# A change to a kernel

A Trainium2 kernel in Tile. Each change is traced through the code before it is run; then its result is given, and at the end why.

## The inputs

From the reference program:

~~~python
D_MODEL = 1024
BATCH = 1
SEQ = 512
DEPTH = 2
CHUNK = 64
N_A = max(1, DEPTH // 2)
N_B = DEPTH - N_A
GDN_HEADS = 8
GDN_HEAD_DIM = 128
GDN_WIDTH = GDN_HEADS * GDN_HEAD_DIM
CONV_WIDTH = 4
SB_HEADS = 16
SB_HEAD_DIM = 64
SB_WIDTH = SB_HEADS * SB_HEAD_DIM
Q_BLOCK = 128
EPS = 1e-6
DEPTH_2 = 1
ATT_HEADS = 16
ATT_KV_HEADS = 2
ATT_HEAD_DIM = 64
WINDOW = 128
ROPE_DIM = ATT_HEAD_DIM // 4
ROPE_THETA = 500000.0
ML_HEADS = 8
ML_QK_DIM = 64
ML_V_DIM = 128
ML_CHUNK = 64
GATE_CAP = 15.0
PEER_HEADS = 8
PEER_KEY_DIM = 128
N_KEYS = 128
N_EXPERTS = N_KEYS * N_KEYS
PEER_TOPK = 16
PEER_TOKEN_BLOCK = 128
ATT_Q_W = ATT_HEADS * ATT_HEAD_DIM
ATT_KV_W = ATT_KV_HEADS * ATT_HEAD_DIM
ML_QK_W = ML_HEADS * ML_QK_DIM
ML_V_W = ML_HEADS * ML_V_DIM
IN_SPLITS = (ATT_Q_W, ATT_KV_W, ATT_KV_W, ML_QK_W, ML_QK_W, ML_V_W, ML_HEADS, ML_HEADS, ML_V_W, D_MODEL, D_MODEL)
IN_WIDTH = ATT_Q_W + 2 * ATT_KV_W + 2 * ML_QK_W + 2 * ML_V_W + 2 * ML_HEADS + 2 * D_MODEL
def setup_inputs(seed=0):
    out = dict(first_inputs(seed))
    for name, value in second_inputs(seed + 1).items():
        if name != "x":
            out[name + "_2"] = value
    return out
def setup_inputs(seed=0):
    import zlib
    import numpy as np
    out = dict(_drawn_inputs(seed))
    spreads = {}
    factors = {'norm_g': 3.134,
     'o_gain_a': 4.105,
     'kv_norm_g': 5.047,
     'b_ada_kv': 3.674,
     'k_gain': 8.0,
     'q_gain_b': 8.0,
     'ml_i_bias_2': 64.0,
     'q_norm_gain_2': 37.782,
     'k_norm_gain_2': 33.661,
     'attn_sinks_2': 64.0,
     'ml_out_norm_gain_2': 30.4,
     'norm1_gain_2': 2.878,
     'norm2_gain_2': 8.0}
    for name, (base, spread) in spreads.items():
        noise = np.random.default_rng([zlib.crc32(name.encode()), seed]).standard_normal(out[name].shape)
        drawn = base * np.exp(spread * noise) if base else spread * noise
        out[name] = __import__('jax').numpy.asarray(drawn.astype(out[name].dtype))
    for name, factor in factors.items():
        out[name] = (out[name] * factor).astype(out[name].dtype)
    return out
~~~

## The kernel

This version passes the check below. Parts that the changes do not touch are left out, as marked.

~~~python
import math
from contextlib import ExitStack, contextmanager
import numpy as np
import concourse.bass as bass
import concourse.tile as tile
from concourse import mybir
from concourse._compat import with_exitstack
F32 = mybir.dt.float32
F32R = mybir.dt.float32r
I32 = mybir.dt.int32
U32 = mybir.dt.uint32
BF16 = mybir.dt.bfloat16
AF = mybir.ActivationFunctionType
ALU = mybir.AluOpType
AX = mybir.AxisListType
P = 128
T = 512
D = 1024
KC = D // P
NT = T // P
EPS = 1e-6
NEG = -float(2.0 ** 100)
# ... lines 23 to 28 stand in the diff
        self._dump = dump
        self.const = ctx.enter_context(tc.tile_pool(name="const", bufs=1))
        self.xp = ctx.enter_context(tc.tile_pool(name="xp", bufs=1))
        self.psst = ExitStack()
        self.ps = self.psst.enter_context(tc.tile_pool(name="ps", bufs=2, space=bass.MemoryType.PSUM))
# ... lines 34 to 41 left out
    def ring(self, blocks, raw, split, part=KC):
# ... lines 43 to 47 left out
    def pj(self):
# ... lines 49 to 53 left out
        return self.ps.tile([P, 512], F32, tag="pj", name=f"pj{self.uid}")
    def psum(self, stack, **bufs):
        self.uid += 1
        self.pp = stack.enter_context(self.tc.tile_pool(name=f"pp{self.uid}", bufs=1, space=bass.MemoryType.PSUM))
        self.pbufs = bufs
        self.tag = next(iter(bufs))
    def pg(self, tag=None):
        self.uid += 1
        tag = tag or self.tag
        return self.pp.tile([P, 512], F32, tag=tag, name=f"{tag}{self.uid}", bufs=self.pbufs[tag])
# ... lines 64 to 75 left out
    def split(self, h, l, src, ea=None, eb=None):
        nc = self.nc
        if ea is None:
            nc.scalar.activation(h, src, AF.Copy)
        else:
            ea.tensor_copy(h, src)
        return (eb or nc.vector).tensor_tensor(l, src, h.bitcast(F32), op=ALU.subtract)
    def mm3(self, out, lh, ll, rh, rl, start, stop):
        mm = self.nc.tensor.matmul
        mm(out, lh, rh, start=start, stop=False)
        mm(out, lh, rl, start=False, stop=False)
        mm(out, ll, rh, start=False, stop=stop)
# ... lines 88 to 91 left out
    def rsqrt(self, pool, src, shape, scale, name, bufs=None):
        nc = self.nc
        n = math.prod(shape)
        v = pool.tile([P, n], F32, tag=f"rv{n}", name=f"rv_{name}", **({} if bufs is None else {"bufs": bufs}))
# ... lines 96 to 98 left out
    def rows_of(self, cols, psum=None):
# ... lines 100 to 109 left out
        self.ident, self.ones, sel = self.load_const(const, ("id", "one", "sel"))
        self.selr = const.tile([P, 16], F32R, name="selr")
        nc.vector.tensor_copy(self.selr, sel[:, :16])
    def col(self, name, i=0, n=None):
        o, w = COLS[name]
        if n is None:
            return self.cols[:, o:o + w]
        return self.cols[:, o + i:o + i + n]
# ... lines 118 to 128 left out
    def ada(self, pool, w, j, bias, out, off=False):
        nc = self.nc
        self.uid += 1
        raw = pool.tile([P, D], F32, tag="ada", name=f"ada{self.uid}")
# ... lines 133 to 140 left out
    def rstd(self, pool, xT, name, psum=None):
# ... lines 142 to 165 left out
        n = pool.tile([P, T], F32, tag=tag, name=f"n_{name}{k}", **({} if bufs is None else {"bufs": bufs}))
# ... lines 167 to 173 left out
    def in_order(self):
        tc, bb = self.tc, self.nc.cur_bb.bb
        n = len(bb.instructions)
        yield
        last = None
        for i in list(bb.instructions)[n:]:
            if i.engine == mybir.EngineType.PE:
                if last is not None:
                    tc.add_manual_dep(i, last.name, mybir.DependencyInfo(
                        mybir.DependencyClass.NoSync, mybir.DependencyReason.DATA), reason="in_order")
                last = i
    def wtile(self, w, j0, n=2, ks=slice(0, KC)):
# ... lines 186 to 189 left out
            raw = self.wr.tile([P, KC, P], F32, tag="raw", name=f"wr{self.uid}_{j}")
# ... lines 191 to 193 left out
        def at(k):
            f = k // self.part
            if f not in parts:
                fs = slice(max(f * self.part, ks.start), min((f + 1) * self.part, ks.stop))
                wh = self.ws.tile([P, self.blocks, self.part, P], F32R, tag="wh", name=f"wh{self.uid}")
                wl = self.ws.tile([P, self.blocks, self.part, P], F32R, tag="wl", name=f"wl{self.uid}")
                o = slice(fs.start - f * self.part, fs.stop - f * self.part)
                for j, raw in enumerate(raws):
                    self.split(wh[:, j, o], wl[:, j, o], raw[:, fs], eb=nc.gpsimd if self.uid % 9 else nc.vector)
                parts[f] = wh, wl
            wh, wl = parts[f]
# ... lines 205 to 210 stand in the diff
            at = self.wtile(w, j0 + g, n, ks)
            if self.part == KC:
                for k in range(ks.start, ks.stop):
                    at(k)
            for j in range(n):
                p = self.pj()
# ... lines 217 to 224 stand in the diff
            at = self.wtile(w, j0 + g, n)
            for i2 in range(0, NT, 2):
                p = self.pj()[:, :2 * n * P].rearrange("p (i c) -> p i c", i=2)
                for i in range(2):
# ... lines 229 to 235 stand in the diff
        for i in range(NT):
            for k in range(KC):
                self.mm3(p[:, i * 16:(i + 1) * 16], H[:, k, i * P:(i + 1) * P], L[:, k, i * P:(i + 1) * P],
                         w16[0][:, k], w16[1][:, k], k == 0, k == KC - 1)
        cb(p[:, :NT * 16].rearrange("p (i c) -> p i c", i=NT))
    def residual(self, w, act, gate, x_in, x_out, scratch=None, parts=(slice(0, KC),)):
        nc = self.nc
        held = {}
        def cb(j, p, first, last):
            src = x_in(j) if first else held.pop(j)
            out = x_out[:, j] if last else src
            if gate is None:
                nc.vector.tensor_tensor(out, src, p, op=ALU.add)
            else:
                nc.vector.scalar_tensor_tensor(out, p, gate[:, j:j + 1], src, op0=ALU.mult, op1=ALU.add)
            held[j] = out
            if last:
                held["sq"] = self.square(out, src if scratch is None else scratch(j), held.get("sq"), nc.vector)
        for ks in parts:
# ... lines 255 to 264 left out
_layout_cols([("norm_g", 16), ("b_ada", 48), ("kv_norm_g", 8), ("b_ada_kv", 16),
              ("conv_w", 96), ("o_gain", 1), ("k_gain", 1), ("q_gain", 1),
# ... lines 267 to 277 stand in the diff
    S1, S2, S3, R1 = (3, 4), (6, 2), (3, 4), 3
    def gdn(self):
# ... lines 280 to 284 left out
        with ExitStack() as st:
            self.ring(1, self.RAW, self.SB_, self.PART)
            self.psum(st, n=2, v0=1, v1=1, s0=1, s1=1)
            hp = st.enter_context(tc.tile_pool(name="g_h", bufs=1))
            rw = st.enter_context(tc.tile_pool(name="g_rows", bufs=1))
# ... lines 290 to 296 left out
            rt = rts.enter_context(tc.tile_pool(name="g_rt", bufs=1))
            with tc.tile_pool(name="g_t", bufs=2) as tmp, tc.tile_pool(name="g_ada0", bufs=self.A0) as ap0:
# ... lines 299 to 309 left out
                for k in range(KC):
# ... lines 311 to 321 left out
                    for cb, (p, raw) in first.items():
                        if k % 2 == 0:
                            parts[cb] = [tmp.tile([P, 2, P], F32R, tag=f"w0{s}", name=f"w0{s}{cb}_{k}", bufs=self.WB) for s in "hl"]
# ... lines 325 to 334 left out
            G, beta, beg, kd, t1, t2, rm = (rt.tile([8, T], F32, name=f"r_{n}") for n in ("G", "beta", "beg", "kd", "t1", "t2", "rm"))
# ... lines 336 to 359 left out
            gcol = rw.tile([P, 4, NT, 8], F32, name="gcol")
            nc.vector.tensor_copy(gcol, pc[:, :4 * NT * 8].rearrange("p (q i h) -> p q i h", q=4, i=NT))
            rr = rw.tile([P, T], F32R, name="rr")
# ... lines 363 to 447 left out
    def gdn_head(self, hd, h, q, k, v, z, gcol, rows, oT):
        nc = self.nc
        dcm, strm, lvs, lv0t = self.masks
        mm = nc.tensor.matmul
# ... lines 452 to 489 left out
        nc.gpsimd.tensor_tensor(B, A, strm.unsqueeze(1).to_broadcast([P, NT, P]), op=ALU.mult)
        for i2 in range(0, NT, 2):
# ... lines 492 to 508 left out
        nc.vector.tensor_tensor(vb, v4(p), rk.unsqueeze(2).to_broadcast([P, NT, P]), op=ALU.mult)
# ... lines 510 to 516 left out
        X, XT = new(f"X{v}", [NT, P], 2), new(f"XT{v}", [NT, P])
        nc.gpsimd.tensor_tensor(X, B, bc(lv0t), op=ALU.mult)
        nc.gpsimd.tensor_tensor(XT, Ls, bc(lvs[0]), op=ALU.mult)
        nc.vector.tensor_tensor(X, bc(self.ident), X, op=ALU.subtract)
        nc.vector.tensor_tensor(XT, bc(self.ident), XT, op=ALU.subtract)
        for lv in range(1, 6):
            Lm = new(f"Lm{v}", [NT, P])
            nc.gpsimd.tensor_tensor(Lm, Ls, bc(lvs[lv]), op=ALU.mult)
            if lv > 1:
# ... lines 526 to 528 left out
                XT = new(f"XT{v}", [NT, P])
# ... lines 530 to 540 left out
            X = X2
# ... lines 542 to 555 left out
        for c in range(T // 64):
            i, b = divmod(c, 2)
            pr, qr = slice(b * 64, b * 64 + 64), slice(64 - b * 64, 128 - b * 64)
# ... lines 559 to 577 left out
        for _ in range(2):
# ... lines 579 to 581 left out
        nc.gpsimd.tensor_tensor(o, o, r.unsqueeze(2).to_broadcast([P, NT, P]), op=ALU.mult)
# ... lines 583 to 586 left out
class Sb(Gdn):
    def headnorm(self, pool, name, gain, out, after=None, swap=None):
        nc = self.nc
        xs = {}
        def cb(g, n, i2, p):
            w = 2 * n
            x = pool.tile([P, T], F32, tag="nsq", name=f"nsq_{name}{g}_{i2}", bufs=3)[:, :w * 128]
            x = x.rearrange("p (i a b) -> p i a b", i=2, b=64)
            pv = p.rearrange("p i (a b) -> p i a b", b=64)
            nc.scalar.activation(x, pv, AF.Square)
            ss = pool.tile([P, 2, w], F32, tag=f"nss{w}", name=f"nss_{name}{g}_{i2}")
            nc.vector.tensor_reduce(ss, x, axis=AX.X, op=ALU.add)
            r = self.rsqrt(pool, ss.rearrange("p i a -> p (i a)"), [2 * w], 1.0 / 64, f"{name}{g}_{i2}")
            r = r.rearrange("p (i a) -> p i a", i=2).unsqueeze(3).to_broadcast([P, 2, w, 64])
            nc.vector.tensor_tensor(x, pv, r, op=ALU.mult)
# ... lines 602 to 609 stand in the diff
                    for t2 in range(0, NT, 2):
                        src = xs[t2][:, :, 2 * j:2 * j + 2]
                        if which:
                            sw = pool.tile([P, 2, 2, 64], F32, tag="nsw", name=f"nsw_{name}{g}_{t2}")
                            for e in range(2):
                                nc.gpsimd.tensor_copy(sw[:, :, e], src[:, :, 1 - e])
                            src = sw
                        for i in range(2):
                            t0 = (t2 + i) * P
                            nc.tensor.transpose(pT[:, t0:t0 + P], src[:, i].rearrange("p a b -> p (a b)"), self.ident)
                    nc.scalar.activation(swap if which else out(g + j), pT, AF.Copy, scale=gain)
        return cb
    def sb(self, x1):
        nc, tc, a = self.nc, self.tc, self.a
        with ExitStack() as st:
# ... lines 625 to 628 left out
            kv = st.enter_context(tc.tile_pool(name="s_kv", bufs=1))
            wk = st.enter_context(tc.tile_pool(name="s_wk", bufs=2))
            big = lambda tag, name: hp.tile([P, KC, T], F32R, tag=tag, name=name)
            kH, kL, hH, hL = big("kH", "kH"), big("kL", "kL"), big("hH1", "hH1"), big("hL1", "hL1")
            idr, sbm, nui = self.load_const(kv, ("id", "sbm", "nui"), F32R)
# ... lines 634 to 637 left out
            sk, sc = kv.tile([P, KC], F32, name="sck"), kv.tile([P, KC], F32, name="sc1")
            nc.vector.scalar_tensor_tensor(sk, self.modk[:, 8:16], 1.0, self.col("kv_norm_g"), op0=ALU.add, op1=ALU.mult)
            nc.vector.scalar_tensor_tensor(sc, self.mod1[:, 8:16], 1.0, self.col("norm_g", 8, 8), op0=ALU.add, op1=ALU.mult)
            qg = kv.tile([P, 1], F32, name="qg8")
            nc.vector.tensor_scalar(qg, self.col("q_gain"), 0.125, None, op0=ALU.mult)
            self.spare = self.SPARE_SB.split()
            self.modnorm(wk, x1, r, sk, self.modk[:, :8], kH, kL, "lk", "q1", 4)
            self.modnorm(wk, x1, r, sc, self.mod1[:, :8], hH, hL, "l1", "q1", 4)
            kT = kv.tile([P, KC, T], F32, name="kT")
# ... lines 647 to 653 stand in the diff
                t = z[j] = wk.tile([P, T], F32, tag="z1", name=f"z1_{j}", bufs=3)
                nc.vector.tensor_scalar(t, p, -80.0, None, op0=ALU.max)
                nc.scalar.activation(t, t, AF.Exp, scale=-1.0)
                nc.scalar.activation(t, t, AF.Ln, bias=1.0)
                nc.scalar.activation(t, t, AF.Exp, scale=-1.0)
                nc.vector.tensor_tensor(t, t, p, op=ALU.mult)
            q = {}
            def query(j):
                q[j] = wk.tile([P, T], F32, tag="q1", name=f"q1_{j}", bufs=4)
                return q[j]
            for j2 in range(0, 8, 2):
                self.proj_tok(a["w_in_b"], j2, 2, (hH, hL), self.headnorm(wk, f"q{j2}", qg, lambda j: query(j2 + j)))
                self.proj_T(a["w_in_b"], 8 + j2, 2, (hH, hL), lambda j, p: silu_z(j2 + j, p))
                for j in (j2, j2 + 1):
                    po = self.sb_pair(wk, j, kT[:, j], q[j], v, idr, sbm, nui, nones)
# ... lines 669 to 674 left out
    def sb_pair(self, wk, j, kT, qT, v, idr, sbm, nui, nones):
        nc = self.nc
        mm = nc.tensor.matmul
# ... lines 678 to 700 left out
        for n in names:
            e = int(n[1])
            for b in {"a": (0,), "b": (1, 3), "c": (2,)}[n[0]]:
                for b2 in range(b, NT):
                    m = nui if b2 == b else nones
                    R = reg(bank, e, b)[:, (b2 - b) * P:]
                    for s in (sH, sL):
                        mm(R, m, reg(s, e, b2), start=False, stop=True, skip_group_check=True)
            wt[n] = wk.tile([P, bank[n].shape[1]], F32, tag="spc" if n[0] == "c" else "sp", name=f"wt{n}_{j}",
                            bufs=2 if n[0] == "c" else self.SP)
            nc.scalar.activation(wt[n], bank[n], AF.Exp)
        po = self.pg()
        with self.in_order():
            for b in range(NT):
                for e in range(2):
                    h = 2 * j + e
                    mm(po[half[e], b * P:], v[:, b, h * 64:(h + 1) * 64], reg(wt, e, b), start=b == 0, stop=b == NT - 1)
        return po
# ... lines 719 to 725 stand in the diff
        pi = pool.tile([P, NT], I32, name="pos_i")
        nc.sync.dma_start(pi, self.a["pos"])
# ... lines 728 to 730 left out
        nc.vector.tensor_tensor(ang, pf.unsqueeze(2).to_broadcast([P, NT, 8]),
                                self.col("invf").unsqueeze(1).to_broadcast([P, NT, 8]), op=ALU.mult)
# ... lines 733 to 749 left out
    def rope(self, pool, cos, sin, gain, w):
        nc = self.nc
        def after(x, i2):
            g = gain.unsqueeze(1).unsqueeze(1).to_broadcast([P, 2, w, 64])
            nc.gpsimd.tensor_tensor(x, x, g, op=ALU.mult)
            c = cos[:, i2:i2 + 2].unsqueeze(2).to_broadcast([P, 2, w, 8])
            s = sin[:, i2:i2 + 2].unsqueeze(2).to_broadcast([P, 2, w, 8])
            t = pool.tile([P, 4, 2, w, 8], F32, tag=f"rope{w}", name="rope_t")
            x1, x2 = x[:, :, :, 0:8], x[:, :, :, 8:16]
            for k, (u, v) in enumerate(((x1, c), (x2, s), (x2, c), (x1, s))):
                nc.vector.tensor_tensor(t[:, k], u, v, op=ALU.mult)
# ... lines 761 to 824 stand in the diff
        nc.sync.dma_start(w16[0], a["w16_in"])
        self.split(w16[1], w16[2], w16[0])
        p = self.pg()
# ... lines 828 to 830 left out
        rt = rw
        rest = [rows[:8, k] for k in range(KC)]
        row = lambda n, w=T: rest.pop() if w == T else rt.tile([8, w], F32, name=f"m_{n}")
        bias = rt.tile([8, 2], F32, name="m_bias")
# ... lines 835 to 837 left out
        nc.scalar.activation(av, pi, AF.Tanh, bias=bias[:, 0:1], scale=1.0 / 15)
        nc.scalar.activation(f, pf, AF.Tanh, bias=bias[:, 1:2], scale=1.0 / 15)
        nc.vector.tensor_scalar(f, f, 15.0, None, op0=ALU.mult)
        nc.scalar.activation(t, f, AF.Abs)
        nc.scalar.activation(t, t, AF.Exp, scale=-1.0)
        nc.scalar.activation(t, t, AF.Ln, bias=1.0)
# ... lines 844 to 869 left out
        nc.scalar.activation(b, b, AF.Exp, scale=-2.0)
# ... lines 871 to 876 left out
        gcol = rw.tile([P, 3, NT, 8], F32, name="mcol")
        nc.vector.tensor_copy(gcol, pc[:, :3 * NT * 8].rearrange("p (q i h) -> p q i h", q=3, i=NT))
        rr = rw.tile([P, T], F32R, name="mrr")
# ... lines 880 to 882 left out
        selp = rw.tile([P, 4, 2, 64], F32R, name="selp")
# ... lines 884 to 886 left out
    def mlstm_pair(self, wk, j, qT, kT, mv, gcol, rr, selp, dcm, mo, hH, hL):
        nc = self.nc
        mm = nc.tensor.matmul
# ... lines 890 to 894 left out
        for e in range(2):
            pr = slice(e * 64, e * 64 + 64)
# ... lines 897 to 906 left out
        PT, W = {}, {}
# ... lines 908 to 916 left out
        with self.in_order():
            for i in range(NT):
                for e in range(2):
                    pr = slice(e * 64, e * 64 + 64)
# ... lines 921 to 925 left out
        at = lambda i, e: num[(2 * i + e) // 3][:, (2 * i + e) % 3]
# ... lines 927 to 946 left out
        d2, ss = new("md2", [NT, 2]), new("mss", [NT, 2])
        o = new("mo_t", [2 * NT, P], 1)
        for g in range(0, 2 * NT, 3):
            n = min(3, 2 * NT - g)
            nc.scalar.activation(d2.rearrange("p i e -> p (i e)")[:, g:g + n], num[g // 3][:, :n, P], AF.Square)
            for k in range(g, g + n):
                nc.scalar.activation(o[:, k], num[g // 3][:, k - g, :P], AF.Square,
                                     accum_out=ss.rearrange("p i e -> p (i e)")[:, k:k + 1])
        nc.vector.tensor_tensor(d2, d2, gcol[:, 2, :, 2 * j:2 * j + 2], op=ALU.max)
        nc.vector.tensor_scalar(d2, d2, EPS, None, op0=ALU.mult)
        nc.vector.scalar_tensor_tensor(d2, ss, 1.0 / 128, d2, op0=ALU.mult, op1=ALU.add)
        d2 = d2.rearrange("p i e -> p (i e)")
# ... lines 959 to 970 left out
    def second(self, x):
        nc, tc, a = self.nc, self.tc, self.a
        w = a["w_in"]
        with ExitStack() as st:
# ... lines 975 to 979 left out
            mix = big("mix", "mix", F32)
            aH, aL = big("aH", "aH"), big("aL", "aL")
            dcm, = self.load_const(ct, ("dcm",))
            rw = st.enter_context(tc.tile_pool(name="m_rw", bufs=1))
            self.ring(2, 2, *self.S2)
            qk = st.enter_context(tc.tile_pool(name="m_qk", bufs=2))
            t = {}
            def mqk(j2):
# ... lines 988 to 995 stand in the diff
                wk = s1.enter_context(tc.tile_pool(name="c_wk", bufs=2))
                c1 = s1.enter_context(tc.tile_pool(name="c_c1", bufs=1))
                idr, wp, wc = self.load_const(c1, ("id", "wp", "wc"), F32R)
                wmask = c1.tile([P, 2, 2 * P], F32R, name="wmask")
                nc.vector.memset(wmask[:, 0, :P].bitcast(F32), NEG)
                nc.vector.tensor_copy(wmask[:, 1, :P], wp.bitcast(F32))
                for i in range(2):
                    nc.vector.tensor_copy(wmask[:, i, P:], wc.bitcast(F32))
                wmask = [wmask[:, i] for i in range(2)]
                cos, sin = self.rope_tables(c1)
                r = self.rstd(wk, x, "l2")
                self.spare = self.SPARE_2.split()
                self.modnorm(wk, x, r, self.col("norm1"), None, hH, hL, "l2", "qT", 4)
                kT, kTs = c1.tile([P, T], F32, name="kT2"), c1.tile([P, T], F32, name="kTs2")
# ... lines 1010 to 1041 stand in the diff
                self.mlgh = rw.tile([P, 8], F32, name="mlgh")
                nc.vector.tensor_scalar(self.mlgh, self.col("ml_gain"), 0.5, None, op0=ALU.mult)
                wk = s2.enter_context(tc.tile_pool(name="m_wk", bufs=2))
                gp = s2.enter_context(tc.tile_pool(name="c_g", bufs=8))
                self.proj_T(a["w_branch_attn"], 0, 8, (aH, aL),
                            lambda j, p: nc.vector.tensor_tensor(mix[:, j], mix[:, j], p, op=ALU.mult))
                mH, mL = big("aH", "mH"), big("aL", "mL")
# ... lines 1049 to 1053 left out
                g, todo = {}, list(range(KC))
                def space(j):
                    g[j] = gp.tile([P, T], F32, tag="gate", name=f"gate{j}")
# ... lines 1057 to 1071 stand in the diff
                    nc.gpsimd.tensor_tensor(mix[:, j], mix[:, j], g[j], op=ALU.add)
                self.proj_T(a["w_branch_mlstm"], 0, 8, (mH, mL), branch)
            self.dump("mix", mix)
            xH, xL = big("hH2", "xH"), big("hL2", "xL")
            for k in range(KC):
                self.split(xH[:, k], xL[:, k], mix[:, k])
            self.residual(a["w_out"], (xH, xL), None, lambda j: x[:, j], x, lambda j: mix[:, j])
            self.dump("x3", x)
        return x
class Peer(Second):
    NH, K = 8, 16
# ... lines 1083 to 1088 left out
    def peer(self, x, out, dense, sparse):
        nc, tc, a = self.nc, self.tc, self.a
        NH, K = self.NH, self.K
        ND = len(dense)
        N = ND * P
        i0, = sparse
        with ExitStack() as st:
            self.ring(2, 3, *self.S3)
            c = st.enter_context(tc.tile_pool(name="p_c", bufs=1))
            dram = st.enter_context(tc.tile_pool(name="p_dram", bufs=1, space=bass.MemoryType.DRAM))
# ... lines 1099 to 1113 stand in the diff
            with tc.tile_pool(name="p_t", bufs=2) as tmp:
                r = self.rstd(tmp, x, "l3")
                self.spare = self.SPARE_P.split()
                for k in range(KC):
                    n = tmp.tile([P, T], F32, tag="n", name=f"n_l3{k}")
                    nc.vector.scalar_tensor_tensor(n, x[:, k], self.col("norm2", k, 1), r, op0=ALU.mult, op1=ALU.mult)
                    self.split(nH[:, k], nL[:, k], n, eb=nc.gpsimd if k % 2 else nc.vector)
                    nc.tensor.transpose(xn[:, k * P:(k + 1) * P], n[:, i0 * P:(i0 + 1) * P], self.ident)
                self.proj_T(a["peer_w_query"], 0, 8, (nH, nL), lambda j, p: nc.scalar.copy(qT[:, j], p))
# ... lines 1123 to 1127 left out
            wk = s1.enter_context(tc.tile_pool(name="p_wk", bufs=1))
            wait = dram.tile([P, P, N], F32, name="wait")
            self.filled, self.share, self.due, self.dve = 0, 0.0, 0.0, 0.0
            self.gs, self.came = [], []
            def fill(share):
# ... lines 1133 to 1145 left out
            self.fill = fill
            gate, d1, d2 = self.peer_pick(wk, i0, qT, keys, small)
            g0 = c.tile([P, NH * K], F32, name="gate0")
            nc.gpsimd.tensor_copy(g0, gate)
            idx = c.tile([P, NH * K], I32, name="idx0")
            nc.vector.scalar_tensor_tensor(d1, d1, float(P), d2, op0=ALU.mult, op1=ALU.add)
            nc.vector.tensor_copy(idx, d1)
            n = NH * K
            self.gs = [(name, s) for name in ("down", "up") for s in range(n)]
            self.idx, self.gate0, self.xn, self.act0 = idx, g0, xn, c.tile([P, n], F32, name="act0")
# ... lines 1156 to 1162 stand in the diff
                self.gathered(*self.came.pop(0))
            s1.close()
            sx.close()
            self.psst.close()
            self.combine(st, x, dense, i0, G, out, wait)
# ... lines 1168 to 1175 left out
    def peer_pick(self, wk, i, qT, keys, small):
        nc = self.nc
        NH, K = self.NH, self.K
        new = lambda tag, shape, dt=F32, bufs=1: wk.tile([P] + shape, dt, tag=tag, name=f"{tag}_{i}", bufs=bufs)
        ts, ti = new("ts", [NH, 2, K], bufs=2), new("ti", [NH, 2, K], U32)
        for h4 in range(0, NH, 4):
            for p in range(2):
                pr = slice(p * 64, p * 64 + 64)
# ... lines 1184 to 1201 left out
        gate = new("gate", [NH, K], bufs=2)
        nc.vector.tensor_tensor(gate, best, best[:, :, 0:1].to_broadcast([P, NH, K]), op=ALU.subtract)
        nc.scalar.activation(gate, gate, AF.Exp)
        sm = new("gsum", [NH])
        nc.vector.tensor_reduce(sm, gate, axis=AX.X, op=ALU.add)
        nc.vector.reciprocal(sm, sm)
        nc.vector.tensor_tensor(gate, gate, sm.unsqueeze(2).to_broadcast([P, NH, K]), op=ALU.mult)
# ... lines 1209 to 1224 left out
        for half in range(2):
            hot = new("hot", [NH, K, K], BF16)
            nc.vector.tensor_tensor(hot.rearrange("p h k c -> p (h k) c"),
                                    place[:, half].rearrange("p h k -> p (h k)").unsqueeze(2).to_broadcast([P, NH * K, K]),
                                    small.unsqueeze(1).to_broadcast([P, NH * K, K]), op=ALU.is_equal)
            nc.vector.tensor_tensor(hot, hot, tif[:, :, half].unsqueeze(2).to_broadcast([P, NH, K, K]), op=ALU.mult)
            o = new(f"part{half}", [NH, K], bufs=2)
            n = K // 2
            while n > 1:
                nc.vector.tensor_tensor(hot[:, :, :, :n], hot[:, :, :, :n], hot[:, :, :, n:2 * n], op=ALU.add)
                n //= 2
# ... lines 1236 to 1242 stand in the diff
        p = self.pg("s")
        for z, s in enumerate((d1, d2, gate)):
# ... lines 1245 to 1262 stand in the diff
                for t4 in range(0, 8, 4):
                    pm = self.pg("m")
                    for t in range(4):
                        nc.tensor.matmul(pm[:, t * P:(t + 1) * P], one[:, t4 + t], two[:, t4 + t], start=True, stop=True)
                    nc.scalar.copy(stage[:, :, t8 + t4:t8 + t4 + 4], pm.rearrange("p (t j) -> p j t", t=4))
            nc.sync.dma_start(Gd[tg], stage)
        return Gd
    def gather(self, n, pool=None, vector=None):
        nc, tc = self.nc, self.tc
        behind = lambda ins: ExitStack() if ins is None else tc.issue_after(ins.ins)
        for _ in range(n):
# ... lines 1274 to 1289 left out
    def table(self, name, j, eb, raw=None):
        h = self.tab.tile([P, KC * P], F32R, tag="th", name=f"{name}h{j}")
        l = self.tab.tile([P, KC * P], F32R, tag="tl", name=f"{name}l{j}")
        raw = (self.raw if raw is None else raw).tile([P, KC * P], F32, tag="raw", name=f"{name}r{j}")
        self.nc.sync.dma_start(raw, self.a[f"peer_{name}_j"][j])
        return h, l, self.split(h, l, raw, eb=eb)
    def activations(self, j, N, eb):
        wh, wl, ins = self.table("down", j, eb)
        pa = self.pj()[:, :N]
        for k in range(KC):
            ks = slice(k * P, (k + 1) * P)
# ... lines 1301 to 1304 left out
    def combine(self, st, x, dense, i0, G, out, wait):
        nc, tc = self.nc, self.tc
        mm = nc.tensor.matmul
        JG, TG, ND = self.JG, self.TG, len(dense)
        N = ND * P
        wk = st.enter_context(tc.tile_pool(name="p_k", bufs=2))
        more = st.enter_context(tc.tile_pool(name="p_raw2", bufs=3, reuse_waits="tile"))
        banks = lambda name, bufs: st.enter_context(
            tc.tile_pool(name=name, bufs=bufs, space=bass.MemoryType.PSUM, reuse_waits="tile"))
        first, gathered, others = banks("p_a", 2), banks("p_s", 1), banks("p_b", 2 * ND - 2)
        po = [[(others if z else first).tile([P, T], F32, tag="acc", name=f"acc{z}_{b}") for b in range(2)] for z in range(ND)]
# ... lines 1316 to 1329 left out
                Gt = wk.tile([P, ND, P // TG, JG, TG], F32, tag="G", name=f"Gt{j}", bufs=3)
# ... lines 1331 to 1351 left out
            o = self.raw.tile([P, D], F32, tag="raw", name=f"o{i}")
# ... lines 1353 to 1366 left out
    same = (p // 64) == (f // 64)
# ... lines 1368 to 1392 left out
    def col(v):
        v = np.asarray(v, f32).reshape(-1, 128)
        return v.T
# ... lines 1396 to 1407 left out
    return np.ascontiguousarray(np.concatenate(parts, axis=1))
# ... lines 1409 to 1452 left out
~~~

## The check

Each version is built for the chip and then run in the instruction-level simulator with its race detector on. The run must end, and the outputs must be finite and agree with the reference within bounds. A version can fail by a data race, a semaphore race, a deadlock, NaN or inf, wrong values, a read of memory that it has not written, or a refusal by the build. The simulator fills memory that was never written with NaN and refuses most reads of bytes that still belong to an earlier tile. Tile gives a tile its slot at its first write; tiles of one tag take their slots in the order in which the code first writes them, while other ready work may be reordered; a deadlock over slots is found when the kernel is built.

## Change 1, to the kernel above

~~~diff
--- before.py
+++ after.py
@@ -23,6 +23,16 @@
 CONST = {n: i for i, n in enumerate((
     "id", "one", "bd", "nui", "sbm", "dcm", "str", "lv0", "lv1", "lv2", "lv3", "lv4", "lv5", "lv0t",
     "wp", "wc", "sel"))}
+def run(steps, n=10 ** 6):
+    for _ in range(n):
+        if next(steps, run) is run:
+            break
+def weave(main, fill, n):
+    owed = 0.0
+    for _ in main:
+        owed += n
+        run(fill, int(owed))
+        owed -= int(owed)
 class Net:
     def __init__(self, ctx, tc, a, dump=None):
         self.ctx, self.tc, self.nc, self.a = ctx, tc, tc.nc, a
@@ -205,6 +215,8 @@
             return wh[:, :n, k % self.part], wl[:, :n, k % self.part]
         return at
     def proj_T(self, w, j0, nblk, act, cb, ks=slice(0, KC)):
+        run(self.proj_steps(w, j0, nblk, act, cb, ks))
+    def proj_steps(self, w, j0, nblk, act, cb, ks=slice(0, KC)):
         H, L = act
         for g in range(0, nblk, self.blocks):
             n = min(self.blocks, nblk - g)
@@ -217,8 +229,14 @@
                 for k in range(ks.start, ks.stop):
                     wh, wl = at(k)
                     self.mm3(p, wh[:, j], wl[:, j], H[:, k], L[:, k], k == ks.start, k == ks.stop - 1)
-                cb(g + j, p)
+                    if k == ks.stop - 1:
+                        cb(g + j, p)
+                    yield
     def proj_tok(self, w, j0, nblk, act, cb):
+        for later in self.proj_tok_steps(w, j0, nblk, act, cb):
+            if later:
+                later()
+    def proj_tok_steps(self, w, j0, nblk, act, cb):
         H, L = act
         for g in range(0, nblk, 2):
             n = min(2, nblk - g)
@@ -229,7 +247,9 @@
                     tt = slice((i2 + i) * P, (i2 + i + 1) * P)
                     for k in range(KC):
                         self.mm3(p[:, i].rearrange("p (j c) -> p j c", j=n), H[:, k, tt], L[:, k, tt], *at(k), k == 0, k == KC - 1)
-                cb(g, n, i2, p)
+                        if k % 2 and not (i and k == KC - 1):
+                            yield
+                yield cb(g, n, i2, p)
     def proj_small(self, w16, act, cb):
         H, L = act
         p = self.pg()
@@ -267,11 +287,10 @@
               ("norm1", 8), ("qn", 64), ("kn", 64), ("ml_gain", 8), ("norm2", 8),
               ("alog", 1), ("dtb", 1), ("mib", 1), ("mfb", 1), ("sink", 16), ("invf", 8)])
 class Gdn(Net):
-    SPARE_SB, SPARE_2, SPARE_P = "pj pj l l", "pj pj l l", "pj pj s s"
+    SPARE_SB, SPARE_2, SPARE_P = "pj pj l l", "pj pj l l", "pj pj s m"
     RAW, SB_, PART = 3, 3, 2
     FIRST, OFF, A0, WB, SPARE_0, SQ = (0, 8, 16), (), 12, 6, "v0", 8
     SP = 5
-    PTB = 4
     YB = 8
     EARLY_A, EARLY_OUT = (slice(0, 7), slice(7, 8)), (slice(0, 6), slice(6, 8))
     RATE, LV = 1.0, 100
@@ -602,8 +621,8 @@
             if after is not None:
                 after(x, i2)
             xs[i2] = x
-            if i2 < NT - 2:
-                return
+            return (lambda: turn(g, n)) if i2 == NT - 2 else None
+        def turn(g, n):
             for j in range(n):
                 for which in (0, 1)[:1 if swap is None else 2]:
                     pT = self.pg(self.TT)
@@ -647,7 +666,7 @@
             v = kv.tile([P, NT, D], F32, name="v")
             self.proj_tok(a["w_kv"], 0, 8, (kH, kL), self.headnorm(wk, "k", self.col("k_gain"), lambda j: kT[:, j]))
             self.proj_tok(a["w_kv"], 8, 8, (kH, kL),
-                          lambda g, n, i, p: nc.scalar.copy(v[:, i:i + 2, g * P:(g + n) * P], p))
+                          lambda g, n, i, p: nc.scalar.copy(v[:, i:i + 2, g * P:(g + n) * P], p) and None)
             oH, oL = big("kH", "oH1"), big("kL", "oL1")
             z = {}
             def silu_z(j, p):
@@ -719,7 +738,8 @@
 TWO_PI_1, TWO_PI_2, TWO_PI_3 = 6.28125, 0.0019350051879882812, 3.019916050561733e-07
 ROUND = 1.5 * 2.0 ** 23
 class Second(Sb):
-    GA, GM = (0, 0, 0, 8), (0, 0, 0, 8)
+    TURN, GA, BESIDE = 6, 10, 2.3
+    GM = 0, 0, 0, 8
     def rope_tables(self, pool):
         nc = self.nc
         n = NT * 8
@@ -761,64 +781,85 @@
             nc.vector.tensor_tensor(x1, t[:, 0], t[:, 1], op=ALU.subtract)
             nc.vector.tensor_tensor(x2, t[:, 2], t[:, 3], op=ALU.add)
         return after
-    def window_pair(self, wk, j, qT, kTx, v, wmask, idr, aH, aL):
+    def window_logits(self, wk, j, t2, qT, kTx, wmask, idr):
         nc = self.nc
         mm = nc.tensor.matmul
         kv = j // 4
-        po = self.pg("l")
         sink = self.col("sink", 2 * j, 2).unsqueeze(1).to_broadcast([P, 2, 2])
-        for t2 in range(0, NT, 2):
-            small = lambda n: wk.tile([P, 2, 2], F32, tag=n, name=f"{n}{j}_{t2}", bufs=3)
-            mx, den, sm = small("mx"), small("den"), small("sm")
-            lg = [self.pg("l").rearrange("p (i s) -> p i s", i=2) for e in range(2)]
-            with self.in_order():
+        small = lambda n: wk.tile([P, 2, 2], F32, tag=n, name=f"{n}{j}_{t2}", bufs=3)
+        mx, den, sm = small("mx"), small("den"), small("sm")
+        lg = [self.pg("l").rearrange("p (i s) -> p i s", i=2) for e in range(2)]
+        for e in range(2):
+            for i in range(2):
+                mm(lg[e][:, i], idr, wmask[t2 + i > 0], start=i == 0, stop=False, skip_group_check=True)
+        for i in range(2):
+            tb = t2 + i
+            n = P if tb == 0 else 2 * P
+            for e in range(2):
+                pr = slice(e * 64, e * 64 + 64)
+                mm(lg[e][:, i, 2 * P - n:], qT[pr, tb * P:(tb + 1) * P], kTx[e == kv][pr, (tb + 1) * P - n:(tb + 1) * P],
+                   start=False, stop=i == 1, skip_group_check=True)
+        for e in range(2):
+            nc.vector.tensor_reduce(mx[:, :, e], lg[e], axis=AX.X, op=ALU.max)
+        nc.vector.tensor_tensor(mx, mx, sink, op=ALU.max)
+        nc.vector.tensor_tensor(den, sink, mx, op=ALU.subtract)
+        nc.vector.tensor_scalar(mx, mx, -1.0, None, op0=ALU.mult)
+        nc.scalar.activation(den, den, AF.Exp)
+        Pm = [wk.tile([P, 2, 2 * P], F32, tag="Pm", name=f"Pm{j}_{t2}_{e}", bufs=4) for e in range(2)]
+        for e in range(2):
+            for i in range(2):
+                nc.scalar.activation(Pm[e][:, i], lg[e][:, i], AF.Exp, bias=mx[:, i, e:e + 1], accum_out=sm[:, i, e:e + 1])
+        nc.vector.tensor_tensor(den, den, sm, op=ALU.add)
+        nc.vector.reciprocal(den, den)
+        for e in range(2):
+            for i in range(2):
+                n = min(t2 + i + 1, 2)
+                x = Pm[e][:, i, (2 - n) * P:]
+                nc.vector.tensor_scalar(x, x, den[:, i, e:e + 1], None, op0=ALU.mult)
+        return Pm
+    def window_turn(self, wk, j, t2, e, Pm):
+        nc = self.nc
+        pT = self.pg("l")
+        k = 0
+        for i in range(2):
+            for b in range(2 - min(t2 + i + 1, 2), 2):
+                nc.tensor.transpose(pT[:, k * P:(k + 1) * P], Pm[e][:, i, b * P:(b + 1) * P], self.ident)
+                k += 1
+        PT = wk.tile([P, 4, P], F32, tag="PT", name=f"PT{j}_{e}_{t2}", bufs=4)
+        (nc.scalar.copy if e else nc.vector.tensor_copy)(PT[:, :k], pT[:, :k * P].rearrange("p (k t) -> p k t", t=P))
+        return PT
+    def window_values(self, j, t2, po, PT, v):
+        mm = self.nc.tensor.matmul
+        kv = j // 4
+        k = 0
+        for tb in (t2, t2 + 1):
+            n = min(tb + 1, 2)
+            for b in range(n):
                 for e in range(2):
-                    for i in range(2):
-                        mm(lg[e][:, i], idr, wmask[t2 + i > 0], start=i == 0, stop=False, skip_group_check=True)
-                for i in range(2):
-                    tb = t2 + i
-                    n = P if tb == 0 else 2 * P
-                    for e in range(2):
-                        pr = slice(e * 64, e * 64 + 64)
-                        mm(lg[e][:, i, 2 * P - n:], qT[pr, tb * P:(tb + 1) * P], kTx[e == kv][pr, (tb + 1) * P - n:(tb + 1) * P],
-                           start=False, stop=i == 1, skip_group_check=True)
-            for e in range(2):
-                nc.vector.tensor_reduce(mx[:, :, e], lg[e], axis=AX.X, op=ALU.max)
-            nc.vector.tensor_tensor(mx, mx, sink, op=ALU.max)
-            nc.vector.tensor_tensor(den, sink, mx, op=ALU.subtract)
-            nc.vector.tensor_scalar(mx, mx, -1.0, None, op0=ALU.mult)
-            nc.scalar.activation(den, den, AF.Exp)
-            Pm = [wk.tile([P, 2, 2 * P], F32, tag="Pm", name=f"Pm{j}_{t2}_{e}", bufs=4) for e in range(2)]
-            for e in range(2):
-                for i in range(2):
-                    nc.scalar.activation(Pm[e][:, i], lg[e][:, i], AF.Exp, bias=mx[:, i, e:e + 1], accum_out=sm[:, i, e:e + 1])
-            nc.vector.tensor_tensor(den, den, sm, op=ALU.add)
-            nc.vector.reciprocal(den, den)
+                    mm(po[e * 64:e * 64 + 64, tb * P:(tb + 1) * P], v[:, tb + 1 - n + b, kv * 64:kv * 64 + 64], PT[e][:, k],
+                       start=b == 0, stop=b == n - 1)
+                k += 1
+    def window_steps(self, wk, q, kTx, v, wmask, idr, aH, aL):
+        units = [(j, t2) for j in range(8) for t2 in range(0, NT, 2)]
+        Pm, po = {}, None
+        for n in range(-1, len(units)):
+            if n + 1 < len(units):
+                j, t2 = units[n + 1]
+                Pm[n + 1] = self.window_logits(wk, j, t2, q[j], kTx, wmask, idr)
+                yield
+            if n < 0:
+                continue
+            j, t2 = units[n]
             PT = []
             for e in range(2):
-                pT = self.pg("l")
-                k = 0
-                for i in range(2):
-                    n = min(t2 + i + 1, 2)
-                    x = Pm[e][:, i, (2 - n) * P:]
-                    nc.vector.tensor_scalar(x, x, den[:, i, e:e + 1], None, op0=ALU.mult)
-                    for b in range(n):
-                        nc.tensor.transpose(pT[:, k * P:(k + 1) * P], x[:, b * P:(b + 1) * P], self.ident)
-                        k += 1
-                PT.append(wk.tile([P, 4, P], F32, tag="PT", name=f"PT{j}_{e}_{t2}", bufs=self.PTB))
-                ev = nc.scalar.copy if e else nc.vector.tensor_copy
-                ev(PT[e][:, :k], pT[:, :k * P].rearrange("p (k t) -> p k t", t=P))
-            k = 0
-            with self.in_order():
-                for i in range(2):
-                    tb = t2 + i
-                    n = min(tb + 1, 2)
-                    for b in range(n):
-                        for e in range(2):
-                            mm(po[e * 64:e * 64 + 64, tb * P:(tb + 1) * P], v[:, tb + 1 - n + b, kv * 64:kv * 64 + 64], PT[e][:, k],
-                               start=b == 0, stop=b == n - 1)
-                        k += 1
-        self.split(aH[:, j], aL[:, j], po)
+                PT.append(self.window_turn(wk, j, t2, e, Pm[n]))
+                yield
+            if t2 == 0:
+                po = self.pg("l")
+            self.window_values(j, t2, po, PT, v)
+            if t2:
+                self.split(aH[:, j], aL[:, j], po)
+            yield
     def gate_rows(self, rows, rw, tmp, act):
         nc, a = self.nc, self.a
         w16 = [tmp.tile([P, KC, 40], dt, tag=f"w16{n}", name=f"w16b{n}", bufs=1) for n, dt in (("", F32), ("h", F32R), ("l", F32R))]
@@ -988,8 +1029,8 @@
                 def keep(name, j, p, scale):
                     t[name, j] = qk.tile([P, T], F32, tag=name, name=f"{name}{j}")
                     nc.scalar.activation(t[name, j], p, AF.Copy, scale=scale)
-                self.proj_T(w, 10 + j2, 2, act, lambda j, p: keep("mq", j2 + j, p, 1.0))
-                self.proj_T(w, 14 + j2, 2, act, lambda j, p: keep("mk", j2 + j, p, 0.125))
+                yield from self.proj_steps(w, 10 + j2, 2, act, lambda j, p: keep("mq", j2 + j, p, 1.0))
+                yield from self.proj_steps(w, 14 + j2, 2, act, lambda j, p: keep("mk", j2 + j, p, 0.125))
             with ExitStack() as s1:
                 self.TT = "l"
                 self.psum(s1, l=6)
@@ -1010,32 +1051,45 @@
                 v = c1.tile([P, NT, P], F32, name="v2")
                 knorm = self.headnorm(wk, "ak", 1.0, lambda j: kT, self.rope(wk, cos, sin, self.col("kn"), 2), kTs)
                 def kvcb(g, n, i2, p):
-                    knorm(0, 1, i2, p[:, :, :P])
                     nc.vector.tensor_copy(v[:, i2:i2 + 2], p[:, :, P:])
+                    return knorm(0, 1, i2, p[:, :, :P])
                 self.proj_tok(w, 8, 2, act, kvcb)
                 q = {}
                 def query(j):
                     q[j] = wk.tile([P, T], F32, tag="qT", name=f"qT{j}", bufs=4)
                     return q[j]
-                def gates(c0, out, todo, n):
+                def gates(c0, out, n0=0, n=KC):
                     def gate(j, p):
                         g = out(j)
                         nc.scalar.activation(g, p, AF.Tanh, scale=0.5)
                         nc.vector.tensor_scalar(g, g, 0.5, 0.5, op0=ALU.mult, op1=ALU.add)
-                    if n:
-                        j0 = todo[0]
-                        self.proj_T(w, c0 + j0, n, act, lambda j, p: gate(j0 + j, p))
-                        del todo[:n]
-                todo = list(range(KC))
-                for j2 in range(0, 8, 2):
-                    self.proj_tok(w, j2, 2, act, self.headnorm(wk, f"aq{j2}", 0.125, lambda j: query(j2 + j),
-                                                               self.rope(wk, cos, sin, self.col("qn"), 4)))
-                    for j in (j2, j2 + 1):
-                        self.window_pair(wk, j, q[j], {True: kT, False: kTs}, v, wmask, idr, aH, aL)
-                    if j2 == 2:
-                        gcol, rr, selp = self.gate_rows(mix, rw, c1, act)
-                    gates(34, lambda j: mix[:, j], todo, self.GA[j2 // 2])
-                mqk(0)
+                    return self.proj_steps(w, c0 + n0, n, act, lambda j, p: gate(n0 + j, p))
+                def queries(j2):
+                    return self.proj_tok_steps(w, j2, 2, act, self.headnorm(wk, f"aq{j2}", 0.125, lambda j: query(j2 + j),
+                                                                            self.rope(wk, cos, sin, self.col("qn"), 4)))
+                def beside():
+                    g = gates(34, lambda j: mix[:, j])
+                    for j2 in (2, 4, 6):
+                        for turn in queries(j2):
+                            yield
+                        for _ in range(self.TURN):
+                            next(g)
+                            yield
+                        turn()
+                        yield
+                        for _ in range(self.GA):
+                            next(g)
+                            yield
+                    yield from g
+                    yield from mqk(0)
+                gcol, rr, selp = self.gate_rows(mix, rw, c1, act)
+                for turn in queries(0):
+                    if turn:
+                        turn()
+                with self.in_order():
+                    fill = beside()
+                    weave(self.window_steps(wk, q, {True: kT, False: kTs}, v, wmask, idr, aH, aL), fill, self.BESIDE)
+                    run(fill)
             self.dump("aH", aH.bitcast(F32))
             with ExitStack() as s2:
                 self.psum(s2, w=2, num=3, pc=1)
@@ -1057,15 +1111,15 @@
                     return g[j]
                 for j2 in range(0, 4, 2):
                     if j2:
-                        mqk(j2)
+                        run(mqk(j2))
                     for j in (j2, j2 + 1):
                         self.proj_T(w, 26 + 2 * j, 2, act, lambda e, p: ogate(2 * j + e, p))
                         mv = wk.tile([P, NT, 2, P + 1], F32, tag="mv", name=f"mv{j}")
                         nc.gpsimd.memset(mv[:, :, :, P:], 1.0)
                         self.proj_tok(w, 18 + 2 * j, 2, act, lambda g, n, i2, p: nc.scalar.copy(
-                            mv[:, i2:i2 + 2, :, :P], p.rearrange("p i (h c) -> p i h c", c=P)))
+                            mv[:, i2:i2 + 2, :, :P], p.rearrange("p i (h c) -> p i h c", c=P)) and None)
                         self.mlstm_pair(wk, j, t["mq", j], t["mk", j], mv, gcol, rr, selp, dcm, lambda h: o[h], mH, mL)
-                        gates(42, space, todo, self.GM[j])
+                        run(gates(42, space, 0, self.GM[j]))
                 self.dump("mH", mH.bitcast(F32))
                 def branch(j, p):
                     nc.vector.tensor_tensor(g[j], g[j], p, op=ALU.mult)
@@ -1099,15 +1153,15 @@
             sx = ExitStack()
             xn = sx.enter_context(tc.tile_pool(name="p_xn", bufs=1, space=bass.MemoryType.PSUM)).tile([P, D], F32, name="xn")
             s1 = ExitStack()
-            self.psum(s1, s=2, m=2)
+            self.psum(s1, s=1, m=2, k=1)
             keys = c.tile([P, NH, P], F32, name="keys")
             nc.sync.dma_start(keys, a["sub_keysT"])
             iota = c.tile([P, P], F32, name="iota")
             nc.gpsimd.iota(iota, [[1, P]], base=0, channel_multiplier=0, allow_small_or_imprecise_dtypes=True)
             small = c.tile([P, self.K], BF16, name="small")
             nc.gpsimd.tensor_copy(small, iota[:, :self.K])
-            iota8 = c.tile([P, P, 8], BF16, name="iota8")
-            nc.gpsimd.tensor_copy(iota8, iota.unsqueeze(2).to_broadcast([P, P, 8]))
+            count = self.pg("k")[:, :P]
+            nc.vector.tensor_copy(count, iota)
             nH, nL = c.tile([P, KC, T], F32R, name="nH"), c.tile([P, KC, T], F32R, name="nL")
             self.gp = st.enter_context(tc.tile_pool(name="p_g", bufs=self.LAG + 2))
             qT = s1.enter_context(tc.tile_pool(name="p_q", bufs=1)).tile([P, NH, T], F32, name="pqT")
@@ -1156,7 +1210,7 @@
             G = []
             for i in dense:
                 gate, d1, d2 = self.peer_pick(wk, i, qT, keys, small)
-                G.append(self.gate_matrix(wk, dram, i, gate, d1, d2, iota, iota8))
+                G.append(self.gate_matrix(wk, dram, i, gate, d1, d2, count))
             fill(1.0)
             self.gather(sum(g[0] == "down" for g in self.gs))
             while self.came:
@@ -1236,7 +1290,7 @@
             nc.vector.tensor_tensor(o, hot[:, :, :, 0], hot[:, :, :, 1], op=ALU.add)
             part.append(o.rearrange("p h k -> p (h k)"))
         return gate.rearrange("p h k -> p (h k)"), part[0], part[1]
-    def gate_matrix(self, wk, dram, i, gate, d1, d2, iota, iota8):
+    def gate_matrix(self, wk, dram, i, gate, d1, d2, count):
         nc = self.nc
         TG = self.TG
         Gd = dram.tile([P // TG, P, P, TG], F32, name=f"G{i}")
@@ -1245,18 +1299,17 @@
             nc.tensor.transpose(p[:, z * P:(z + 1) * P], s, self.ident)
         sl = wk.tile([P, 3, P], F32, tag="slots", name=f"slots{i}", bufs=2)
         nc.scalar.copy(sl, p[:, :3 * P].rearrange("p (z t) -> p z t", z=3))
-        slb = wk.tile([P, P], BF16, tag="slotsb", name=f"slotsb{i}", bufs=2)
-        nc.scalar.copy(slb, p[:, P:2 * P])
         for tg in range(P // TG):
             stage = wk.tile([P, P, TG], F32, tag="stage", name=f"stage{i}_{tg}", bufs=2)
             for t8 in range(0, TG, 8):
                 self.fill(self.BUILD / 16)
                 tt = slice(tg * TG + t8, tg * TG + t8 + 8)
                 one = wk.tile([P, 8, P], F32, tag="one", name=f"one{i}_{tg}_{t8}", bufs=2)
-                nc.vector.tensor_tensor(one, iota.unsqueeze(1).to_broadcast([P, 8, P]),
+                nc.vector.tensor_tensor(one, count.unsqueeze(1).to_broadcast([P, 8, P]),
                                         sl[:, 0, tt].unsqueeze(2).to_broadcast([P, 8, P]), op=ALU.is_equal)
                 hot = wk.tile([P, P, 8], BF16, tag="hot2", name=f"hot{i}_{tg}_{t8}", bufs=2)
-                nc.vector.tensor_tensor(hot, iota8, slb[:, tt].unsqueeze(1).to_broadcast([P, P, 8]), op=ALU.is_equal)
+                nc.vector.tensor_tensor(hot, count.unsqueeze(2).to_broadcast([P, P, 8]),
+                                        sl[:, 1, tt].unsqueeze(1).to_broadcast([P, P, 8]), op=ALU.is_equal)
                 two = wk.tile([P, 8, P], F32, tag="two", name=f"two{i}_{tg}_{t8}", bufs=2)
                 nc.gpsimd.tensor_tensor(two, hot.rearrange("p j t -> p t j"),
                                         sl[:, 2, tt].unsqueeze(2).to_broadcast([P, 8, P]), op=ALU.mult)
~~~

### Trace

1. The hunks in order.
 - `run` and `weave` are new Python drivers for generators.
 - `proj_T`/`proj_tok` wrap `proj_steps`/`proj_tok_steps`, with `cb` before the last yield.
 - `SPARE_P` becomes "pj pj s m"; `PTB` goes.
 - `headnorm` returns its transposes as a callable `turn`.
 - Two copy callbacks gain `and None`.
 - `window_pair` splits into logits, turn and values, driven by `window_steps` (tags l, Pm, PT, mx/den/sm).
 - `mqk` becomes a generator, `gates` returns one, `gate_rows` moves up, and `beside` is woven under one `in_order`.
 - Peer PSUM becomes s=1, m=2, k=1, with `count` in PSUM replacing `iota8`; `slotsb` goes.

2. Drivers. `next(steps, run) is run` uses the function as sentinel, so an exhausted generator ends the loop. `weave` calls `run(fill, int(owed))` with 2 or 3. With nblk=0 (`GM[0..2]`) `proj_steps` yields nothing and `run` returns. Closed.

3. `proj_tok` callbacks. For i2=0 `headnorm` returns None; for i2=2 it returns a lambda, and `if later: later()` runs it at once, as before. `kvcb` copies v and then returns knorm's value, with g=0, n=1, so `turn(0, 1)` writes kT and kTs. The `and None` callbacks yield None if the instruction is truthy; a falsy one would not be called either. Closed. Callbacks in left-out lines cannot be checked.

4. Is `q[j]` defined before `window_logits` asks for it? `proj_tok_steps` yields, per i2, 4 (i=0) + 3 (i=1) + 1 = 8, so 16. `beside` then yields 6 for TURN, and `turn()` runs in step 23. The period is 16+6+1+10 = 33, so the turns run at fill steps 23, 56 and 89. Main yields once for n=-1 and four times per unit, three for the last. Logits of unit m run after 1+4(m-1) yields. For q[2], m=4: 13 yields, 29 fill steps, above 23. For q[4], m=8: 29 yields, 66 steps, above 56. For q[6], m=12: 45 yields, 103 steps, above 89. No KeyError.

5. Tag qT has 4 bufs. q4 and q5 are written at fill step 56, about main yield 25; the last reader of q1 is logits m=3, before yield 10. q6 and q7 come at about yield 39; q3's last reader, m=7, is before yield 26. No write waits for a later PE instruction.

6. `next(g)` inside `beside`: a StopIteration there would become a RuntimeError. `gates` yields 8 blocks × 8 = 64; 3 × 16 = 48 are taken. The rest go through `yield from g`, then mqk(0) with 32. Is `turn` the callable and not None? The last value of `queries` is `yield cb(...)` for i2=2, the lambda. Closed.

7. Weight ring. Can two half-read weight groups hold all slots of wh/wl? S2 gives part=2, hence 4 parts per group, with 6 split buffers. The gate stream pauses for queries only after 16 steps, which is exactly one group of 2 blocks × 8 k. The next `wtile` comes only on the next `next(g)`. One group is open at a time, and the turn at step 6 uses no weights.

8. PSUM slots under the long `in_order`. Banks: ps 2 + l 6 = 8. Every PE instruction in the block follows code order, so a PE wait for a slot must be released without a later PE instruction. Live in code order at the worst: `po` (from values at t2=0 to those at t2=2), one open projection tile if it falls on l, and two `lg` or one pT. That is 4 of 6. Evacuations are ACT and DVE work on earlier results. Could a round-robin slot order fail, with `po` outliving six later l tiles? The old `po` outlived 2×(2+2) = 8 l tiles with 6 bufs, so slots come from a free pool. No cycle follows.

9. SBUF tags there. Pm has 4 bufs: logits(n+1) makes 2 while Pm[n] holds 2; turn(n) reads Pm[n] in code before logits(n+2). PT: 2 per unit of 4. nsq has 3 bufs: two live to the turn, which precedes the next queries. mq and mk: two tiles each of 2. All fit.

10. Accumulation flags. lg: the mask at i=0 has start, clearing the bank's bits; i=1 without start overwrites; the QK matmuls add. The order is now kept by the outer `in_order`. po: for tb=1, e=0 start, e=1 start, e=0 add, e=1 add. The halves lie in different quadrants, and the Trainium skill's PSUM page says the clear covers bank × written quadrants only and leaves data, so finished tb columns survive. Interleaved projection matmuls use other banks. Nothing clears an open group.

11. Window indices. At t2=0 turn makes k=3 (tb0:b1, tb1:b0, b1), copies `PT[:, :3]`, and values reads k=0,1,2. At t2=2 both are 4. Old `x[:, b*P]` started at (2-n)*P; new b runs from 2-n to 1, the same columns, all scaled before. `v[:, tb+1-n+b]` is unchanged. `split` runs at t2=2, after both halves.

12. `gate_rows` now precedes everything on mix. It uses `mix` rows as scratch and needs only act, rw and c1, all existing; gates overwrite mix[:, j] later in code, and Tile tracks those overlaps. gcol, rr and selp lie in rw, which outlives s1. `mqk(0)` writes t inside s1 from the qk pool, which is open outside; pair j=0 reads it later. mqk(2) is wrapped in `run`. `gates(42, space, 0, 8)` at j=3 fills g[0..7] before `branch`.

13. Peer PSUM: ps 2 + xn 2 + s 1 + m 2 + k 1 = 8 banks. `count` is one tile of tag k, written once and never reused for k; its [:, :P] is filled by VectorE from iota before any read. fp32 into PSUM satisfies the 4-byte write rule of the Trainium skill's PSUM page. `one` and `hot` each take one PSUM input and one SBUF input; that page allows at most one tensor from PSUM. GpSimd touches only `two`, `hot` and `sl`, all in SBUF.

14. Values: count.unsqueeze(2) [P,P,1] against sl[:,1,tt].unsqueeze(1) [P,1,8] gives [P,P,8], matching hot. Comparing fp32 slot numbers to 0..127 equals the old bf16 comparison, which is exact there. Output 0/1 in BF16 is exact.

15. Tag s with one buffer: `gate_matrix` fills p, ACT copies it, then it is free. Whether `peer_pick` or `rstd` holds two s tiles at once lies in left-out lines. The printed h4/p loops give no sign of it. The m tiles stay two, one per t4. SBUF only shrinks.

16. Weighing. The riskiest access is the l-slot use by `po` and woven projections under one PE chain; at most 4 of 6 are live and evacuation needs no later PE work. The q schedule leaves 6 to 14 fill steps of margin. The remaining doubt is the single s bank in unprinted lines. The forecast is a pass.

Verdict before the run: it passes the check (chance of passing: 85 in 100).

### Result

The version passed the check. It also gave the right result on a Trainium2 chip.

## Why change 1 passed

A near version deadlocked:

~~~text
DeadlockException: Deadlock detected!
Tile wr563_0_9596 (needed by I-9597, InstDMACopy from kernel.py::201) is waiting for a slot of tag 'raw' of pool 'wr518' (bufs=2); all of that tag's slots are held by wr560_0_9553, wr560_1_9555.
If the tiles on a line above must be live at the same time, raise bufs= for their tag or give some of them another tag.
  line 1502, in kernel: with tile.TileContext(nc, schedule_with_timeline_sim=True) as tc:
~~~

From that version to this one:

~~~diff
--- before.py
+++ after.py
@@ -739,5 +739,5 @@
 ROUND = 1.5 * 2.0 ** 23
 class Second(Sb):
-    TURN, GA, BESIDE = 6, 13, 2.3
+    TURN, GA, BESIDE = 6, 10, 2.3
     GM = 0, 0, 0, 8
     def rope_tables(self, pool):
~~~

The riskiest place is the pause of the gate stream `g` in `beside`, where `queries(j2)` takes a weight group from the same ring. `TURN, GA, BESIDE = 6, 10, 2.3` keeps it right: 6 + 10 = 16 calls of `next(g)`, and a group is 2 blocks × 8 values of k = 16 yields of `proj_steps`. The pause thus falls on a group boundary, after all four parts have been split and before the next `wtile`.

`self.ring(2, 2, *self.S2)` gives tag raw two slots, and one group takes both. With 13, 6 + 13 = 19 = 16 + 3 steps run. The second group has then reached k = 0, 1, 2, so parts 0 and 1 are split, while parts 2 and 3 still need its raw tiles. `queries(4)` then calls `wtile`, whose first load finds no slot. The gate splits that would free the slots stand later in the code: their wh and wl tiles are first written after the query group's tiles of the same tags, and those wait for the query group's raw tiles. `in_order` itself ties only the PE instructions. The message shows this shape: wr563_0_9596 waits for 'raw' (bufs=2), held by wr560_0_9553 and wr560_1_9555. That wr560 is the gate group and wr563 the query group is likely; the message does not say so. The rule comes from the message and the code.

The trace in hindsight. The forecast was right. Step 7 decided it: "exactly one group of 2 blocks × 8 k" is the property the near version loses. It asked about wh/wl and never counted raw, the tag with two slots that actually ran out. Step 8 is false in "The old `po` outlived 2×(2+2) = 8 l tiles": a slot is taken at the first write, which came in the value matmuls at t2=0, after four of those tiles; only the 4 tiles of t2=2 fell within its life. So the inference to a free pool does not follow. Steps 4 and 5 recount correctly (turns at 23, 56, 89; logits at 29, 66, 103). Steps 3, 12 and 15 rested partly on left-out lines; the pass settles the single s bank for the checker, and the chip gave the right result.

To carry over. When projections become generators that share one weight ring under a fixed PE order, check that each pause of one stream before another loads weights falls where no raw tile still has an unissued split, counting steps per group against the raw slots.
